# A change to a kernel

A Trainium2 kernel in Tile for eight cores. Each change is traced through the code before it is run; then its result is given, and at the end why.

## The inputs

From the reference program:

~~~python
D_MODEL = 2048
BATCH = 1
SEQ = 256
DEPTH = 1
CHUNK = 64
RET_WIDTH = D_MODEL // 2
ATT_WIDTH = D_MODEL - RET_WIDTH
RET_HEADS = 8
ATT_HEADS = 8
RET_HEAD_DIM = RET_WIDTH // RET_HEADS
ATT_HEAD_DIM = ATT_WIDTH // ATT_HEADS
MIX_WIDTH = RET_WIDTH + ATT_WIDTH
IN_WIDTH = 4 * RET_WIDTH + 3 * ATT_WIDTH
LEFT_CHUNKS = 8
BAND = (LEFT_CHUNKS + 1) * CHUNK
REL_CLIP = 128
REL_SIZE = (CHUNK - 1) + REL_CLIP + 1
D_FF = 4 * D_MODEL
ROPE_BASE = 10000.0
EPS = 1e-6
GN_EPS = 1e-5
kernel_name = "hymba_retention_chunkattn_sqrelu_block"
_drawn_inputs = setup_float32
def setup_float32(seed: int = 0) -> dict:
    key = jax.random.key(0)
    ks = jax.random.split(key, 12)
    f32 = jnp.float32
    nrm = lambda k, shape, scale: jax.random.normal(k, shape, f32) * scale
    return {
        "x": jax.random.normal(ks[0], (BATCH, SEQ, D_MODEL), f32),
        "norm1_g": 1.0 + nrm(ks[1], (DEPTH, D_MODEL), 0.05),
        "w_in": nrm(ks[2], (DEPTH, D_MODEL, IN_WIDTH), D_MODEL ** -0.5),
        "ret_norm_g": 1.0 + nrm(ks[3], (DEPTH, RET_WIDTH), 0.05),
        "q_norm_g": 1.0 + nrm(ks[4], (DEPTH, ATT_HEAD_DIM), 0.05),
        "k_norm_g": 1.0 + nrm(ks[5], (DEPTH, ATT_HEAD_DIM), 0.05),
        "rel_bias": nrm(ks[6], (DEPTH, ATT_HEADS, REL_SIZE), 0.2),
        "w_out": nrm(ks[7], (DEPTH, MIX_WIDTH, D_MODEL), MIX_WIDTH ** -0.5),
        "norm2_g": 1.0 + nrm(ks[8], (DEPTH, D_MODEL), 0.05),
        "w_ff1": nrm(ks[9], (DEPTH, D_MODEL, D_FF), D_MODEL ** -0.5),
        "w_ff2": nrm(ks[10], (DEPTH, D_FF, D_MODEL), D_FF ** -0.5),
    }
def setup_float32(seed=0):
    import zlib
    import numpy as np
    out = dict(_drawn_inputs(seed))
    spreads = {}
    factors = {'ret_norm_g': 2.876, 'q_norm_g': 8.0, 'k_norm_g': 8.0, 'rel_bias': 3.01}
    for name, (base, spread) in spreads.items():
        noise = np.random.default_rng([zlib.crc32(name.encode()), seed]).standard_normal(out[name].shape)
        drawn = base * np.exp(spread * noise) if base else spread * noise
        out[name] = __import__('jax').numpy.asarray(drawn.astype(out[name].dtype))
    for name, factor in factors.items():
        out[name] = (out[name] * factor).astype(out[name].dtype)
    return out
def setup_inputs():
    return {k: jnp.asarray(v).astype(jnp.bfloat16) for k, v in setup_float32(0).items()}
~~~

## The kernel

This version passes the check below.

~~~python
import numpy as np
import ml_dtypes
import concourse.bass as bass
from concourse import mybir
BF = mybir.dt.bfloat16
F32 = mybir.dt.float32
ALU = mybir.AluOpType
ACTF = mybir.ActivationFunctionType
AX = mybir.AxisListType
NPBF = ml_dtypes.bfloat16
RANKS = ("core_a", "core_b", "hbm")
def input_shard_spec():
    return {
        "w_out": (None, None, RANKS),
        "w_ff1": (None, None, RANKS),
        "w_ff2": (None, None, RANKS),
        "norm2_g": (None, RANKS),
    }
def _tables():
    half = 64
    inv = 10000.0 ** (-np.arange(half, dtype=np.float64) / half)
    ang = inv[:, None] * np.arange(256)[None, :]
    cs = np.zeros((128, 2, 256), np.float32)
    cs[:64, 0] = np.cos(ang)
    cs[64:, 0] = np.cos(ang)
    cs[:64, 1] = np.sin(ang)
    cs[64:, 1] = -np.sin(ang)
    dec = np.zeros((4, 128, 2, 384), np.float32)
    pos = np.arange(256)
    ok = (pos[None, :] // 64) >= (pos[:, None] // 64)
    for h in range(8):
        lg = np.log1p(-np.exp2(-(5.0 + h)))
        m = np.exp(lg * np.abs(pos[:, None] - pos[None, :])) * ok * 128.0 ** -0.5
        dec[h // 2, :, h % 2, :256] = m[:128, :]
        dec[h // 2, :, h % 2, 256:] = m[128:, 128:]
    eye = np.eye(128, dtype=np.float32)
    mats = np.stack([eye, eye[::-1]], axis=1)
    row = np.zeros((1, 2, 128), np.float32)
    row[0, 0, :64] = 1.0
    row[0, 1, 64:] = -1e30
    return cs, dec, mats, row
def kernel(tc, ins, outs):
    nc = tc.nc
    G = [list(range(8))]
    cs_np, dec_np, mats_np, row_np = _tables()
    cs_d = nc.inline_tensor(cs_np.astype(NPBF), "rope_tab")
    dec_d = nc.inline_tensor(dec_np.astype(NPBF), "decay_tab")
    mats_d = nc.inline_tensor(mats_np.astype(NPBF), "mats_tab")
    row_d = nc.inline_tensor(row_np.astype(NPBF), "row_tab")
    r_d = nc.dram_tensor("rel_ext", [2, 384], BF, kind="Internal")
    x, out = ins["x"][0], outs[0][0]
    w_in = ins["w_in"][0]
    win_v = w_in.rearrange("(k p) (s h c) -> p k s h c", p=128, s=7, h=4)
    w1_v = ins["w_ff1"][0].rearrange("(k p) c -> p k c", p=128)
    w2_v = ins["w_ff2"][0].rearrange("(r i p) c -> p i r c", p=128, i=8)
    wo_v = ins["w_out"][0].rearrange("(k p) c -> p k c", p=128)
    with (
        tc.sbuf_pool(name="sb", bufs=1) as sb,
        tc.psum_pool(name="ps", bufs=1) as pp,
    ):
        def after(dma, op):
            tc.add_manual_dep(dma.ins, op.ins.name, mybir.DependencyInfo(mybir.DependencyClass.Sync, mybir.DependencyReason.DATA), reason="dma turn")
        def st(shape, dt, name):
            return sb.tile(shape, dt, name=name, tag=name)
        arm_tags = [0]
        def at(shape, dt, name):
            arm_tags[0] += 1
            return sb.tile(shape, dt, name=name, tag=f"arm{arm_tags[0]}")
        def acc(i, name):
            return pp.tile([128, 2, 256], F32, name=name, tag=f"A{i}")
        def misc(name, dt=F32, n=512):
            return pp.tile([128, n], dt, name=name, tag="B", bufs=3)
        xs = st([128, 2, 2048], BF, "xs")
        wih = [sb.tile([128, 8, 4, 256], BF, name=f"wi{i}", tag=f"big{i}") for i in range(2)]
        def wi(kt, s):
            return wih[kt // 8][:, kt % 8, s]
        wo = st([128, 16, 256], BF, "wo")
        w1 = st([128, 16, 1024], BF, "w1")
        x_v = x.rearrange("(b p) c -> p b c", p=128)
        def load_x(eng, c):
            eng.dma_start(out=xs[:, :, c * 512:(c + 1) * 512], in_=x_v[:, :, c * 512:(c + 1) * 512])
        with tc.manual_schedule(engines={mybir.EngineType.PE, mybir.EngineType.SP, mybir.EngineType.DVE, mybir.EngineType.Activation}):
            mats = st([128, 2, 128], BF, "mats")
            g1row = st([16, 128], BF, "g1row")
            load_x(nc.scalar, 0)
            nc.scalar.dma_start(out=mats[:], in_=mats_d[:])
            nc.scalar.dma_start(out=g1row[:], in_=ins["norm1_g"][0].rearrange("(k p) -> k p", p=128))
            nc.scalar.preload_act_table_set("natural_log_exp_and_others")
            idle = st([128, 512], BF, "idle")
            nc.vector.memset(idle[:], 1.0)
            pid = nc.partition_id()
            hp = nc.s_assert_within(pid >> 1, 0, 3, skip_runtime_bounds_check_because="pid is in range(8)")
            ident, flip = mats[:, 0], mats[:, 1]
            grow = st([6, 128], BF, "grow")
            rel = st([2, 192], BF, "rel")
            nc.gpsimd.dma_start(out=rel[:], in_=ins["rel_bias"][0].rearrange("(h j) r -> h j r", j=2)[bass.ds(hp, 1)].rearrange("o j r -> (o j) r"))
            nc.gpsimd.dma_start(out=grow[4:6], in_=ins["ret_norm_g"][0].rearrange("(h j p) -> h j p", p=128, j=2)[bass.ds(hp, 1)].rearrange("o j p -> (o j) p"))
            nc.gpsimd.dma_start(out=grow[0:1], in_=ins["q_norm_g"][:])
            nc.gpsimd.dma_start(out=grow[1:2], in_=ins["k_norm_g"][:])
            nc.gpsimd.dma_start(out=grow[2:4], in_=ins["norm2_g"][0].rearrange("(b p) -> b p", p=128))
            def spin(n, name):
                junk_ps = misc(name)
                for _ in range(n):
                    nc.tensor.matmul(junk_ps[:], idle[:, 0:128], idle[:], start=True, stop=True)
            ones = st([128, 128], BF, "ones")
            nc.vector.memset(ones[:], 1.0 / 128.0)
            ones_f = st([128, 128], F32, "ones_f")
            nc.vector.memset(ones_f[:], 1.0)
            eps = st([128, 2], F32, "eps")
            nc.vector.memset(eps[:, 0:1], 1e-5)
            nc.vector.memset(eps[:, 1:2], 1e-6)
            onecol = st([128, 1], BF, "onecol")
            nc.vector.memset(onecol[:], 1.0)
            g1f = st([128, 16], F32, "g1f")
            def gain1():
                g1_ps = pp.tile([128, 16], BF, name="g1_ps", tag="B", bufs=3)
                nc.tensor.transpose(g1_ps[:], g1row[:], mats[0:16, 0, 0:16])
                nc.vector.tensor_copy(g1f[:], g1_ps[:])
            gf = st([128, 7], F32, "gf")
            def gains():
                g_ps = pp.tile([128, 6], BF, name="g_ps", tag="B", bufs=3)
                nc.tensor.transpose(g_ps[:], grow[:], mats[0:6, 0, 0:6])
                nc.vector.tensor_copy(gf[:, 0:6], g_ps[:])
                nc.vector.scalar_tensor_tensor(gf[:, 6:7], gf[:, 0:1], 128.0 ** -0.5, gf[:, 1:2], ALU.mult, ALU.mult)
            rext = st([2, 384], BF, "rext")
            nc.gpsimd.tensor_copy(rext[:, 0:128], rel[:, 191:192].to_broadcast([2, 128]))
            nc.gpsimd.tensor_copy(rext[:, 128:319], rel[:, 190::-1])
            nc.gpsimd.tensor_copy(rext[:, 319:384], rel[:, 0:1].to_broadcast([2, 65]))
            nc.gpsimd.dma_start(out=r_d[:], in_=rext[:])
            r_ap = r_d[:]
            xT = st([128, 16, 256], BF, "xT")
            junk = st([128, 2, 512], BF, "junk")
            ss4 = st([128, 2, 4], F32, "ss4")
            rstd = st([128, 2], F32, "rstd")
            var_x = st([128, 2], F32, "var_x")
            rb = st([128, 256], F32, "rb")
            mix = st([128, 2, 256], BF, "mix")
            xo = st([128, 2, 256], BF, "xo")
            def flip_x(c):
                for k2 in range(2):
                    tp = pp.tile([128, 2, 256], BF, name=f"tp{c}{k2}", tag="B", bufs=3)
                    for j in range(2):
                        kt = 4 * c + 2 * k2 + j
                        for b in range(2):
                            nc.tensor.transpose(tp[:, j, b * 128:(b + 1) * 128], xs[:, b, kt * 128:(kt + 1) * 128], ident)
                    for j in range(2):
                        kt = 4 * c + 2 * k2 + j
                        if j == 0 or c == 0:
                            nc.vector.tensor_scalar(xT[:, kt], tp[:, j], g1f[:, kt:kt + 1], None, ALU.mult)
                        else:
                            nc.scalar.mul(xT[:, kt], tp[:, j], g1f[:, kt:kt + 1])
            def squares(c):
                for b in range(2):
                    nc.scalar.activation(junk[:, b], xs[:, b, c * 512:(c + 1) * 512], ACTF.Square, accum_out=ss4[:, b, c:c + 1])
            def row_scale():
                nc.vector.reduce_sum(var_x[:], ss4[:], axis=AX.X)
                nc.vector.tensor_scalar(var_x[:], var_x[:], 1.0 / 2048, 1e-6, ALU.mult, ALU.add)
                nc.scalar.activation(rstd[:], var_x[:], ACTF.Ln)
                nc.scalar.activation(rstd[:], rstd[:], ACTF.Exp, scale=-0.5)
            def row_scale_all(dg):
                for b in range(2):
                    nc.vector.tensor_scalar(dg[:, b], ident, rstd[:, b:b + 1], None, ALU.mult)
                rb_ps = misc("rb_ps", n=256)
                for b in range(2):
                    nc.tensor.matmul(rb_ps[:, b * 128:(b + 1) * 128], ones_f[:], dg[:, b], start=True, stop=True)
                nc.scalar.copy(rb[:], rb_ps[:])
            def load_chunk(first_seg, nseg, c):
                for kt in (2 * c, 2 * c + 1):
                    nc.sync.dma_start(out=wih[0][:, kt, 0:nseg], in_=win_v[:, kt, first_seg:first_seg + nseg, bass.ds(hp, 1), :].rearrange("p s o c -> p (s o) c"))
            def load_seg(first_seg, s):
                nc.sync.dma_start(out=wih[1][:, :, s], in_=win_v[:, 8:16, first_seg + s, bass.ds(hp, 1)].rearrange("p k o c -> p k (o c)"))
            def load_head(first_seg, nseg):
                load_chunk(first_seg, nseg, 0)
                load_x(nc.sync, 1)
                load_chunk(first_seg, nseg, 1)
                load_x(nc.sync, 2)
                load_chunk(first_seg, nseg, 2)
                load_x(nc.sync, 3)
                load_chunk(first_seg, nseg, 3)
            def proj_t(ps, s, kts):
                for kt in kts:
                    for j in range(2):
                        nc.tensor.matmul(ps[:, j], wi(kt, s)[:, j * 128:(j + 1) * 128], xT[:, kt], start=(kt == 0 and j == 0), stop=(kt == 15 and j == 1))
            def proj_h(ps, s, kts, j):
                for kt in kts:
                    nc.tensor.matmul(ps[:], wi(kt, s)[:, j * 128:(j + 1) * 128], xT[:, kt], start=(kt == 0), stop=(kt == 15))
            def proj_v(ps, s, kts):
                for kt in kts:
                    for b in range(2):
                        nc.tensor.matmul(ps[:, b], xT[:, kt, b * 128:(b + 1) * 128], wi(kt, s), start=(kt == 0 and b == 0), stop=(kt == 15 and b == 1))
            def front(segs):
                spin(3, "spin0")
                gain1()
                turns = {0: (0,), 3: (1,), 6: (2,), 7: (3,)}
                for kt in range(8):
                    for c in turns.get(kt, ()):
                        if c:
                            squares(c)
                        flip_x(c)
                        if c == 0:
                            squares(c)
                    for f, ps, s in segs:
                        f(ps, s, [kt])
                gains()
                row_scale()
            HI = range(8, 16)
            flat = lambda t: t[:].rearrange("p h t -> p (h t)")
            with tc.If((pid & 1) == 0) as cmp:
                load_head(0, 4)
                cs = at([128, 2, 256], BF, "cs")
                dec = at([128, 2, 384], BF, "dec")
                load_seg(0, 1)
                nc.sync.dma_start(out=cs[:], in_=cs_d[:])
                load_seg(0, 0)
                load_seg(0, 2)
                nc.sync.dma_start(out=dec[:], in_=dec_d[bass.ds(hp, 1)].rearrange("o p h f -> p (o h) f"))
                load_seg(0, 3)
                psq, psk, psv = acc(0, "rq"), acc(1, "rk"), acc(2, "rv")
                psg = [pp.tile([128, 256], F32, name=f"rg{h}", tag=f"A{3 + h}") for h in range(2)]
                front([(proj_t, psk, 1), (proj_t, psq, 0), (proj_v, psv, 2), *((lambda ps, s, kts, h=h: proj_h(ps, s, kts, h), psg[h], 3) for h in range(2))])
                proj_t(psk, 1, HI)
                row_scale_all(at([128, 2, 128], F32, "rdg"))
                ct = at([128, 256], BF, "ct")
                sn = at([128, 256], BF, "sn")
                nc.gpsimd.tensor_tensor(ct[:], cs[:, 0], rb[:], ALU.mult)
                nc.gpsimd.tensor_tensor(sn[:], cs[:, 1], rb[:], ALU.mult)
                def rope(ps, nm):
                    raw = at([128, 2, 256], BF, nm + "w")
                    u = at([128, 2, 256], BF, nm + "u")
                    v = at([128, 2, 256], BF, nm + "v")
                    o = at([128, 2, 256], BF, nm + "o")
                    nc.scalar.copy(raw[:], ps[:])
                    nc.vector.tensor_tensor(u[:], raw[:], ct[:].unsqueeze(1).to_broadcast([128, 2, 256]), ALU.mult)
                    nc.vector.tensor_tensor(v[0:64], raw[64:128], sn[64:128].unsqueeze(1).to_broadcast([64, 2, 256]), ALU.mult)
                    nc.vector.tensor_tensor(v[64:128], raw[0:64], sn[0:64].unsqueeze(1).to_broadcast([64, 2, 256]), ALU.mult)
                    nc.vector.tensor_tensor(o[:], u[:], v[:], ALU.add)
                    return o
                kT = rope(psk, "rk_")
                proj_t(psq, 0, HI)
                qT = rope(psq, "rq_")
                proj_v(psv, 2, HI)
                vw = at([128, 2, 256], BF, "vw")
                vs = at([128, 4], F32, "vs")
                vT = at([128, 2, 256], BF, "vT")
                def blk(b, h):
                    return (slice(None), b, slice(h * 128, (h + 1) * 128))
                def center_v(h, eng=nc.vector):
                    for b in range(2):
                        nc.scalar.activation(vw[blk(b, h)], psv[blk(b, h)], ACTF.Copy, scale=rstd[:, b:b + 1], accum_out=vs[:, 2 * h + b:2 * h + b + 1])
                    eng.tensor_scalar(vs[:, 2 * h:2 * h + 2], vs[:, 2 * h:2 * h + 2], 1.0 / 128, None, ALU.mult)
                    for b in range(2):
                        eng.tensor_scalar(vT[blk(b, h)], vw[blk(b, h)], vs[:, 2 * h + b:2 * h + b + 1], None, ALU.subtract)
                sp, sm, y, ysq, var = [], [], [], [], []
                rs = at([128, 2, 256], F32, "rrs")
                gz = at([128, 2, 256], F32, "gz")
                gc = at([128, 2, 256], F32, "gc")
                t = at([128, 2, 256], F32, "rt")
                def mask(h):
                    sm.append(at([128, 384], BF, f"rsm{h}"))
                    nc.vector.tensor_tensor(sm[h][:], sp[h][:], dec[:, h], ALU.mult)
                def values(h):
                    y.append(pp.tile([128, 256], F32, name=f"ry{h}", tag=f"A{h}"))
                    nc.tensor.matmul(y[h][:], vT[:, 0, h * 128:(h + 1) * 128], sm[h][:, 0:256], start=True, stop=False)
                    nc.tensor.matmul(y[h][:, 128:256], vT[:, 1, h * 128:(h + 1) * 128], sm[h][:, 256:384], start=False, stop=True)
                    ysq.append(at([128, 256], BF, f"rysq{h}"))
                    nc.scalar.square(ysq[h][:], y[h][:])
                def variance(h):
                    var.append(misc(f"rvar{h}", n=256))
                    nc.tensor.matmul(var[h][:], ones[:], ysq[h][:], start=True, stop=True)
                    nc.scalar.activation(rs[:, h], var[h][:], ACTF.Ln, bias=eps[:, 0:1])
                def gate(h):
                    nc.vector.tensor_tensor(gz[:, h], psg[h][:], rb[:], ALU.mult)
                    nc.vector.tensor_scalar(gc[:, h], gz[:, h], -43.0, None, ALU.max)
                    nc.scalar.activation(gc[:, h], gc[:, h], ACTF.Exp, scale=-1.0)
                    nc.scalar.activation(gc[:, h], gc[:, h], ACTF.Ln, bias=1.0)
                def merge(h):
                    nc.vector.scalar_tensor_tensor(t[:, h], rs[:, h], 0.5, gc[:, h], ALU.mult, ALU.add)
                    nc.scalar.activation(t[:, h], t[:, h], ACTF.Exp, scale=-1.0)
                    nc.vector.scalar_tensor_tensor(gz[:, h], gz[:, h], gf[:, 4 + h:5 + h], y[h][:], ALU.mult, ALU.mult)
                def finish(h):
                    nc.vector.tensor_tensor(mix[:, h], gz[:, h], t[:, h], ALU.mult)
                proj_h(psg[0], 3, range(8, 14), 0)
                for h in range(2):
                    s_ps = misc(f"rs{h}", n=384)
                    nc.tensor.matmul(s_ps[:, 0:256], kT[:, h, 0:128], qT[:, h, :], start=True, stop=True)
                    nc.tensor.matmul(s_ps[:, 256:384], kT[:, h, 128:256], qT[:, h, 128:256], start=True, stop=True)
                    sp.append(s_ps)
                center_v(0)
                mask(0)
                proj_h(psg[0], 3, range(14, 16), 0)
                center_v(1, nc.gpsimd)
                gate(0)
                mask(1)
                proj_h(psg[1], 3, range(8, 11), 1)
                values(0)
                proj_h(psg[1], 3, range(11, 13), 1)
                variance(0)
                proj_h(psg[1], 3, range(13, 14), 1)
                values(1)
                merge(0)
                proj_h(psg[1], 3, range(14, 16), 1)
                gate(1)
                finish(0)
                variance(1)
                spin(16, "spin2")
                merge(1)
                finish(1)
            with cmp.Else():
                arm_tags[0] = 0
                load_head(4, 3)
                row = at([1, 2, 128], BF, "row")
                han = at([128, 2, 256], BF, "han")
                load_seg(4, 1)
                nc.sync.dma_start(out=row[:], in_=row_d[:])
                load_seg(4, 0)
                nc.sync.dma_start(out=han[:], in_=bass.AP(r_ap.tensor, 0, [[1, 128], [384, 2], [1, 256]]))
                load_seg(4, 2)
                psq, psk, psv = acc(0, "aq"), acc(1, "ak"), acc(2, "av")
                front([(proj_t, psk, 1), (proj_t, psq, 0), (proj_v, psv, 2)])
                dg = at([128, 2, 128], BF, "adg")
                for b in range(2):
                    nc.vector.tensor_scalar(dg[:, b], ident, var_x[:, b:b + 1], 128e-6, ALU.mult, ALU.mult)
                proj_t(psk, 1, HI)
                def sumsq(ps, nm):
                    zq = at([128, 2, 256], BF, nm + "zq")
                    for h in range(2):
                        nc.scalar.square(zq[:, h], ps[:, h])
                    return zq
                def qknorm(ps, zq, nm, gain):
                    ms = misc(nm + "ms")
                    for h in range(2):
                        nc.tensor.matmul(ms[:, h * 256:(h + 1) * 256], ones[:], zq[:, h], start=(h == 0), stop=False)
                        for b in range(2):
                            c0 = h * 256 + b * 128
                            nc.tensor.matmul(ms[:, c0:c0 + 128], ones[:], dg[:, b], start=False, stop=(h == 1 and b == 1))
                    rs = at([128, 2, 256], F32, nm + "rs")
                    o = at([128, 2, 256], BF, nm + "o")
                    for h in range(2):
                        nc.scalar.activation(rs[:, h], ms[:, h * 256:(h + 1) * 256], ACTF.Ln)
                        nc.scalar.activation(rs[:, h], rs[:, h], ACTF.Exp, scale=-0.5)
                        if gain is None:
                            nc.vector.tensor_tensor(o[:, h], ps[:, h], rs[:, h], ALU.mult)
                        else:
                            nc.vector.scalar_tensor_tensor(o[:, h], ps[:, h], gain, rs[:, h], ALU.mult, ALU.mult)
                    return o
                kz = sumsq(psk, "ak_")
                proj_t(psq, 0, range(8, 12))
                kT = qknorm(psk, kz, "ak_", None)
                proj_t(psq, 0, range(12, 16))
                qz = sumsq(psq, "aq_")
                QB = ((0, 128), (128, 384))
                sps = [misc(f"as{h}", n=384) for h in range(2)]
                for h in range(2):
                    nc.tensor.matmul(sps[h][:, 0:128], flip, han[:, h, 128:256], start=True, stop=False)
                    nc.tensor.matmul(sps[h][:, 128:384], flip, han[:, h, :], start=False, stop=False)
                    for n1 in (128, 384):
                        nc.tensor.matmul(sps[h][:, n1 - 128:n1], row[:, 0], row[:, 1], start=False, stop=False)
                proj_v(psv, 2, range(8, 10))
                qT = qknorm(psq, qz, "aq_", gf[:, 6:7])
                proj_v(psv, 2, range(10, 16))
                for h in range(2):
                    for b, (n0, n1) in enumerate(QB):
                        nc.tensor.matmul(sps[h][:, n0:n1], qT[:, h, b * 128:(b + 1) * 128], kT[:, h, 0:n1 - n0], start=False, stop=(b == 1))
                spin(4, "spin5")
                nm = at([128, 2, 2], F32, "anm")
                sm = at([128, 2, 2], F32, "asm")
                p = at([128, 2, 384], BF, "ap")
                ri = at([128, 2, 2], F32, "ari")
                di = at([128, 2, 2, 128], BF, "adi")
                for h in range(2):
                    for b, (n0, n1) in reversed(list(enumerate(QB))):
                        nc.vector.tensor_reduce(nm[:, h, b:b + 1], sps[h][:, n0:n1], AX.X, ALU.max, negate=True)
                        nc.scalar.activation(p[:, h, n0:n1], sps[h][:, n0:n1], ACTF.Exp, bias=nm[:, h, b:b + 1], accum_out=sm[:, h, b:b + 1])
                vA = at([128, 2, 256], BF, "vA")
                for b in range(2):
                    nc.scalar.mul(vA[:, b], psv[:, b], rstd[:, b:b + 1])
                pts = []
                for h in range(2):
                    nc.vector.reciprocal(ri[:, h], sm[:, h])
                    for b in range(2):
                        nc.vector.tensor_scalar(di[:, h, b], ident, ri[:, h, b:b + 1], None, ALU.mult)
                    pt_ps = pp.tile([128, 384], F32, name=f"apt{h}", tag=f"A{3 + h}")
                    nc.tensor.matmul(pt_ps[:, 0:128], p[:, h, 0:128], di[:, h, 0], start=True, stop=True)
                    nc.tensor.matmul(pt_ps[:, 128:256], p[:, h, 128:256], di[:, h, 1], start=True, stop=True)
                    nc.tensor.matmul(pt_ps[:, 256:384], p[:, h, 256:384], di[:, h, 1], start=True, stop=True)
                    pts.append(pt_ps)
                for h in range(2):
                    pt = at([128, 384], BF, f"aptS{h}")
                    if h == 0:
                        nc.scalar.copy(pt[:], pts[h][:])
                    else:
                        nc.vector.tensor_copy(pt[:], pts[h][:])
                    y = pp.tile([128, 256], F32, name=f"ay{h}", tag=f"A{h}")
                    nc.tensor.matmul(y[:], vA[:, 0, h * 128:(h + 1) * 128], pt[:, 0:256], start=True, stop=False)
                    nc.tensor.matmul(y[:, 128:256], vA[:, 1, h * 128:(h + 1) * 128], pt[:, 256:384], start=False, stop=True)
                    nc.scalar.copy(mix[:, h], y[:])
                spin(10, "spin3")
            nc.sync.dma_start(out=xo[:], in_=x.rearrange("(b p) (r c) -> p b r c", p=128, r=8)[:, :, bass.ds(pid, 1)].rearrange("p b o c -> p b (o c)"))
            for c in range(2):
                nc.sync.dma_start(out=wo[:, 8 * c:8 * c + 8], in_=wo_v[:, 8 * c:8 * c + 8])
            w1_e = w1[:].rearrange("p (r b) c -> p b r c", b=2)
            w1_ve = w1_v.rearrange("p (r b) c -> p b r c", b=2)
            w2h = [sb.tile([128, 4, 8, 256], BF, name=f"w2{i}", tag=f"big{i}") for i in range(2)]
            def load_w1(n):
                b, c = divmod(n, 4)
                return nc.sync.dma_start(out=w1_e[:, b, 2 * c:2 * c + 2], in_=w1_ve[:, b, 2 * c:2 * c + 2])
            def load_w2(i):
                return nc.sync.dma_start(out=w2h[i // 4][:, i % 4], in_=w2_v[:, i])
            for n in range(4):
                load_w1(n)
            mixall = [st([128, 8, 256], BF, f"mixall{j}") for j in range(2)]
            hall = [st([128, 8, 256], BF, f"hall{j}") for j in range(2)]
            ssall = st([128, 8, 2], F32, "ssall")
            hid = [st([128, 8, 512], BF, f"hid{i}") for i in range(4)]
            fin = [st([128, 8, 256], BF, f"fin{b}") for b in range(2)]
            shared = [t[:] for t in (*mixall, *hall, ssall, *hid, *fin)]
            AG = "R p f -> S p R f"
            with tc.collective(replica_groups=G, shared_outs=shared, sems=11) as cc:
                sems = list(cc.sems)
                def gather(dst, src):
                    s = sems.pop(0)
                    inc = cc.remote_dma_broadcast_einops(dst[:], src, remote_sem=s, repeat=AG)
                    cc.wait_inc(s, inc, acquire=[dst[:]])
                for j in range(2):
                    gather(mixall[j], mix[:, j])
                    if j == 0:
                        turn = cc.last_trigger
                    else:
                        after(load_w1(4), turn)
                        load_w1(5)
                hT = st([128, 2, 256], BF, "hT")
                x1T = st([128, 2, 256], BF, "x1T")
                sqT = st([128, 2, 256], BF, "sqT")
                pso = [misc(f"pso{b}", n=256) for b in range(2)]
                for cb in range(2):
                    for b in range(2):
                        nc.tensor.matmul(pso[cb][:, b * 128:(b + 1) * 128], xo[:, b, cb * 128:(cb + 1) * 128], ident, start=(b == 0), stop=False)
                def out_part(j, cb):
                    for r in range(8):
                        kt = r + j if r % 2 == 0 else 8 + r - 1 + j
                        nc.tensor.matmul(pso[cb][:], wo[:, kt, cb * 128:(cb + 1) * 128], mixall[j][:, r], start=False, stop=(j == 1 and r == 7))
                out_part(0, 0)
                out_part(0, 1)
                for cb in range(2):
                    out_part(1, cb)
                    if cb == 1:
                        spin(6, "spin4")
                    op = nc.scalar.mul(hT[:, cb], pso[cb][:], gf[:, 2 + cb:3 + cb])
                    gather(hall[cb], hT[:, cb])
                    if cb == 1:
                        after(load_w1(6), op)
                        load_w1(7)
                        for i in range(6):
                            load_w2(i)
                    nc.vector.tensor_copy(x1T[:, cb], pso[cb][:])
                    nc.scalar.square(sqT[:, cb], pso[cb][:])
                pf = [acc(i, f"ff{i}") for i in range(4)]
                aT = st([128, 4, 2, 256], BF, "aT")
                def own_x1():
                    ssp = misc("ssp", n=2)
                    for b in range(2):
                        for cb in range(2):
                            nc.tensor.matmul(ssp[:, b:b + 1], sqT[:, cb, b * 128:(b + 1) * 128], onecol[:], start=(cb == 0), stop=(cb == 1))
                    ssl = st([128, 2], F32, "ssl")
                    nc.vector.tensor_copy(ssl[:], ssp[:])
                    gather(ssall, ssl[:])
                    xt_ps = pp.tile([128, 2, 256], BF, name="xt_ps", tag="B", bufs=3)
                    for b in range(2):
                        for cb in range(2):
                            nc.tensor.transpose(xt_ps[:, b, cb * 128:(cb + 1) * 128], x1T[:, cb, b * 128:(b + 1) * 128], ident)
                    x1 = st([128, 2, 256], BF, "x1")
                    nc.vector.tensor_copy(x1[:], xt_ps[:])
                    return x1
                x1 = None
                for r in range(8):
                    if r == 4:
                        x1 = own_x1()
                    for i in range(8):
                        nc.tensor.matmul(pf[i // 2][:, i % 2], w1[:, 2 * r, i * 128:(i + 1) * 128], hall[0][:, r], start=(r == 0 and i % 2 == 0), stop=False)
                for n in range(4):
                    for r in range(8):
                        for i in range(2):
                            c0 = (2 * n + i) * 128
                            nc.tensor.matmul(pf[n][:, i], w1[:, 2 * r + 1, c0:c0 + 128], hall[1][:, r], start=False, stop=(r == 7 and i == 1))
                    rl = sb.tile([128, 2, 256], F32, name=f"rl{n}", tag="rl", bufs=2)
                    for i in range(2):
                        nc.scalar.activation(rl[:, i], pf[n][:, i], ACTF.Relu)
                        op = nc.vector.tensor_tensor(aT[:, n, i], rl[:, i], rl[:, i], ALU.mult)
                    gather(hid[n], aT[:, n].rearrange("p i t -> p (i t)"))
                    if n == 3:
                        after(load_w2(6), op)
                        load_w2(7)
                r2 = st([128, 2], F32, "r2")
                nc.vector.reduce_sum(r2[:], ssall[:].rearrange("p r b -> p b r"), axis=AX.X)
                nc.vector.tensor_scalar(r2[:], r2[:], 1.0 / 2048, 1e-6, ALU.mult, ALU.add)
                nc.vector.reciprocal(r2[:], r2[:])
                py = [misc(f"py{b}", n=256) for b in range(2)]
                yo = st([128, 2, 256], BF, "yo")
                out_v = out.rearrange("(b p) (r c) -> b p r c", p=128, r=8)
                for b, i0, i1 in ((0, 0, 6), (1, 0, 4), (0, 6, 8), (1, 4, 8)):
                    for i in range(i0, i1):
                        for r in range(8):
                            nc.tensor.matmul(py[b][:], hid[i // 2][:, r, (i % 2) * 256 + b * 128:(i % 2) * 256 + (b + 1) * 128], w2h[i // 4][:, i % 4, r], start=(i == 0 and r == 0), stop=(i == 7 and r == 7))
                    if i1 == 8:
                        nc.vector.scalar_tensor_tensor(yo[:, b], py[b][:], r2[:, b:b + 1], x1[:, b], ALU.mult, ALU.add)
                        gather(fin[b], yo[:, b])
                        nc.sync.dma_start(out=out_v[b], in_=fin[b][:])
~~~

## The check

Each version is built for the chip and then run in the instruction-level simulator with its race detector on. The run must end, and the outputs must be finite and agree with the reference within bounds. A version can fail by a data race, a semaphore race, a deadlock, NaN or inf, wrong values, a read of memory that it has not written, or a refusal by the build. The simulator fills memory that was never written with NaN and refuses most reads of bytes that still belong to an earlier tile. Tile gives a tile its slot at its first write; tiles of one tag take their slots in the order in which the code first writes them, while other ready work may be reordered; a deadlock over slots is found when the kernel is built. The race detector takes semaphore waits and drains, with what follows from them, as order. Queue order serves between TensorE's matmuls and transposes, except in the row-tile case below; on another engine it does not order a compute instruction's write after an earlier compute instruction's read, whatever the distance. It also counts as data races, when nothing orders them, two engines on one PSUM bank and 32-partition quadrant, reads included; two matmuls from different row tiles of one tiling mode into one bank and quadrant; and two Pool instructions in which different Q7 cores both read or both write the same 16 partitions, the cores being counted from each operand's start partition. A wait on an engine's compute instruction covers its earlier compute instructions. Most reads of SBUF or PSUM bytes last written under another tensor's name are refused, padding included.

## Change 1, to the kernel above

~~~diff
--- before.py
+++ after.py
@@ -204,6 +204,7 @@
                 gains()
                 row_scale()
             HI = range(8, 16)
+            nc.gpsimd.tensor_copy(xo[:], xs[:].rearrange("p b (r c) -> p b r c", r=8)[:, :, bass.ds(pid, 1)].rearrange("p b o c -> p b (o c)"))
             flat = lambda t: t[:].rearrange("p h t -> p (h t)")
             with tc.If((pid & 1) == 0) as cmp:
                 load_head(0, 4)
@@ -262,21 +263,25 @@
                     y.append(pp.tile([128, 256], F32, name=f"ry{h}", tag=f"A{h}"))
                     nc.tensor.matmul(y[h][:], vT[:, 0, h * 128:(h + 1) * 128], sm[h][:, 0:256], start=True, stop=False)
                     nc.tensor.matmul(y[h][:, 128:256], vT[:, 1, h * 128:(h + 1) * 128], sm[h][:, 256:384], start=False, stop=True)
+                def square(h):
                     ysq.append(at([128, 256], BF, f"rysq{h}"))
                     nc.scalar.square(ysq[h][:], y[h][:])
                 def variance(h):
                     var.append(misc(f"rvar{h}", n=256))
                     nc.tensor.matmul(var[h][:], ones[:], ysq[h][:], start=True, stop=True)
+                def log_var(h):
                     nc.scalar.activation(rs[:, h], var[h][:], ACTF.Ln, bias=eps[:, 0:1])
                 def gate(h):
                     nc.vector.tensor_tensor(gz[:, h], psg[h][:], rb[:], ALU.mult)
                     nc.vector.tensor_scalar(gc[:, h], gz[:, h], -43.0, None, ALU.max)
+                def gate_exp(h):
                     nc.scalar.activation(gc[:, h], gc[:, h], ACTF.Exp, scale=-1.0)
+                def gate_log(h):
                     nc.scalar.activation(gc[:, h], gc[:, h], ACTF.Ln, bias=1.0)
                 def merge(h):
                     nc.vector.scalar_tensor_tensor(t[:, h], rs[:, h], 0.5, gc[:, h], ALU.mult, ALU.add)
+                    nc.vector.scalar_tensor_tensor(gz[:, h], gz[:, h], gf[:, 4 + h:5 + h], y[h][:], ALU.mult, ALU.mult)
                     nc.scalar.activation(t[:, h], t[:, h], ACTF.Exp, scale=-1.0)
-                    nc.vector.scalar_tensor_tensor(gz[:, h], gz[:, h], gf[:, 4 + h:5 + h], y[h][:], ALU.mult, ALU.mult)
                 def finish(h):
                     nc.vector.tensor_tensor(mix[:, h], gz[:, h], t[:, h], ALU.mult)
                 proj_h(psg[0], 3, range(8, 14), 0)
@@ -291,18 +296,24 @@
                 center_v(1, nc.gpsimd)
                 gate(0)
                 mask(1)
-                proj_h(psg[1], 3, range(8, 11), 1)
+                proj_h(psg[1], 3, range(8, 12), 1)
                 values(0)
-                proj_h(psg[1], 3, range(11, 13), 1)
+                proj_h(psg[1], 3, range(12, 16), 1)
+                values(1)
+                gate(1)
+                gate_exp(0)
+                square(0)
                 variance(0)
-                proj_h(psg[1], 3, range(13, 14), 1)
-                values(1)
+                gate_log(0)
+                log_var(0)
+                square(1)
+                variance(1)
+                spin(13, "spin2")
+                gate_exp(1)
                 merge(0)
-                proj_h(psg[1], 3, range(14, 16), 1)
-                gate(1)
+                gate_log(1)
+                log_var(1)
                 finish(0)
-                variance(1)
-                spin(16, "spin2")
                 merge(1)
                 finish(1)
             with cmp.Else():
@@ -386,16 +397,12 @@
                     pts.append(pt_ps)
                 for h in range(2):
                     pt = at([128, 384], BF, f"aptS{h}")
-                    if h == 0:
-                        nc.scalar.copy(pt[:], pts[h][:])
-                    else:
-                        nc.vector.tensor_copy(pt[:], pts[h][:])
+                    nc.scalar.copy(pt[:], pts[h][:])
                     y = pp.tile([128, 256], F32, name=f"ay{h}", tag=f"A{h}")
                     nc.tensor.matmul(y[:], vA[:, 0, h * 128:(h + 1) * 128], pt[:, 0:256], start=True, stop=False)
                     nc.tensor.matmul(y[:, 128:256], vA[:, 1, h * 128:(h + 1) * 128], pt[:, 256:384], start=False, stop=True)
-                    nc.scalar.copy(mix[:, h], y[:])
+                    nc.vector.tensor_copy(mix[:, h], y[:])
                 spin(10, "spin3")
-            nc.sync.dma_start(out=xo[:], in_=x.rearrange("(b p) (r c) -> p b r c", p=128, r=8)[:, :, bass.ds(pid, 1)].rearrange("p b o c -> p b (o c)"))
             for c in range(2):
                 nc.sync.dma_start(out=wo[:, 8 * c:8 * c + 8], in_=wo_v[:, 8 * c:8 * c + 8])
             w1_e = w1[:].rearrange("p (r b) c -> p b r c", b=2)
@@ -406,7 +413,7 @@
                 return nc.sync.dma_start(out=w1_e[:, b, 2 * c:2 * c + 2], in_=w1_ve[:, b, 2 * c:2 * c + 2])
             def load_w2(i):
                 return nc.sync.dma_start(out=w2h[i // 4][:, i % 4], in_=w2_v[:, i])
-            for n in range(4):
+            for n in range(3):
                 load_w1(n)
             mixall = [st([128, 8, 256], BF, f"mixall{j}") for j in range(2)]
             hall = [st([128, 8, 256], BF, f"hall{j}") for j in range(2)]
@@ -426,8 +433,8 @@
                     if j == 0:
                         turn = cc.last_trigger
                     else:
-                        after(load_w1(4), turn)
-                        load_w1(5)
+                        after(load_w1(3), turn)
+                        load_w1(4)
                 hT = st([128, 2, 256], BF, "hT")
                 x1T = st([128, 2, 256], BF, "x1T")
                 sqT = st([128, 2, 256], BF, "sqT")
@@ -448,9 +455,10 @@
                     op = nc.scalar.mul(hT[:, cb], pso[cb][:], gf[:, 2 + cb:3 + cb])
                     gather(hall[cb], hT[:, cb])
                     if cb == 1:
-                        after(load_w1(6), op)
+                        after(load_w1(5), op)
+                        load_w1(6)
                         load_w1(7)
-                        for i in range(6):
+                        for i in range(4):
                             load_w2(i)
                     nc.vector.tensor_copy(x1T[:, cb], pso[cb][:])
                     nc.scalar.square(sqT[:, cb], pso[cb][:])
@@ -487,9 +495,9 @@
                         nc.scalar.activation(rl[:, i], pf[n][:, i], ACTF.Relu)
                         op = nc.vector.tensor_tensor(aT[:, n, i], rl[:, i], rl[:, i], ALU.mult)
                     gather(hid[n], aT[:, n].rearrange("p i t -> p (i t)"))
-                    if n == 3:
-                        after(load_w2(6), op)
-                        load_w2(7)
+                    if n >= 2:
+                        after(load_w2(2 * n), op)
+                        load_w2(2 * n + 1)
                 r2 = st([128, 2], F32, "r2")
                 nc.vector.reduce_sum(r2[:], ssall[:].rearrange("p r b -> p b r"), axis=AX.X)
                 nc.vector.tensor_scalar(r2[:], r2[:], 1.0 / 2048, 1e-6, ALU.mult, ALU.add)
@@ -497,7 +505,7 @@
                 py = [misc(f"py{b}", n=256) for b in range(2)]
                 yo = st([128, 2, 256], BF, "yo")
                 out_v = out.rearrange("(b p) (r c) -> b p r c", p=128, r=8)
-                for b, i0, i1 in ((0, 0, 6), (1, 0, 4), (0, 6, 8), (1, 4, 8)):
+                for b, i0, i1 in ((0, 0, 4), (1, 0, 4), (0, 4, 6), (1, 4, 6), (0, 6, 8), (1, 6, 8)):
                     for i in range(i0, i1):
                         for r in range(8):
                             nc.tensor.matmul(py[b][:], hid[i // 2][:, r, (i % 2) * 256 + b * 128:(i % 2) * 256 + (b + 1) * 128], w2h[i // 4][:, i % 4, r], start=(i == 0 and r == 0), stop=(i == 7 and r == 7))
~~~

### Trace

1. The diff, in order.
- Hunk 1 adds `nc.gpsimd.tensor_copy(xo[:], xs[...][:, :, bass.ds(pid, 1)]...)` after `HI = range(8, 16)`, before `with tc.If((pid & 1) == 0)`. Buffers `xs`, `xo`.
- Hunk 2 splits `values`, `variance`, `gate` into `square`, `log_var`, `gate_exp`, `gate_log`, and moves the `gz` product in `merge` ahead of the Exp. Buffers `ysq`, `rs`, `gc`, `gz`, `t`.
- Hunk 3 reorders the retention tail; `psg[1]` tiles run 8–11 then 12–15; `spin2` goes from 16 to 13. Banks A0, A1, A4, tag B.
- Hunk 4 copies `pt` on ScalarE and `mix` on VectorE in the other arm, and removes the DMA from `x` into `xo`.
- Hunks 5–8 shift the `w1` and `w2` loads later (3 early; 3, 4 after the first gather's trigger; 5–7 and w2 0–3; then 4–5 and 6–7).
- Hunk 9 runs the `py` loop in six pieces.

2. Hunk 1, operands. `xs` is `[128, 2, 2048]`; with r=8 each piece is 256 columns, so the source is `[128, 2, 256]` from column 256·pid, matching `xo` `[128, 2, 256]`, both BF in SBUF. Dim 0 is the partition, and the copy touches no PSUM. The bytes are numerically those the removed DMA fetched: columns 256·pid of rows `(b p)`. The Pool queue already uses `hp`, derived from `pid`, in its DMAs. Does Pool legality stop it? Nothing printed does; shape and memory fit.

3. Hunk 1, who writes `xs` before this read? The writers are the calls of `load_x`. In code order the first is `load_x(nc.scalar, 0)`, at the head of the scheduled block, covering columns 0:512. The other three are `load_x(nc.sync, 1)`, `load_x(nc.sync, 2)` and `load_x(nc.sync, 3)`, all in the body of `load_head`. Defining `load_head` emits nothing; it is called as `load_head(0, 4)` and `load_head(4, 3)`, both inside the arms of the `If`. The added copy is emitted before the `If` opens. `flip_x` and `squares`, which read the later columns, run from `front`, also inside the arms after `load_head`, so earlier readers were safe.

4. By core:
- pid 0 reads columns 0:256 and pid 1 reads 256:512: written by the scalar DMA, and the read-after-write dependency makes Pool wait for it.
- pid 2 reads 512:768, the first half of chunk 1, whose DMA stands later in the code.
- pid 4 reads 1024:1280 (chunk 2); pid 7 reads 1792:2048 (chunk 3).
So for pids 2 to 7 the bytes have no writer ahead of the copy.

5. Could a dependency reverse this? Dependencies are drawn from the trace order of accesses: a write traced after a read becomes write-after-read, so the three sync DMAs wait for the Pool copy, or are at best independent of it. Pool is not listed among `manual_schedule(engines=...)`, so it may be reordered among ready work, but an overlapping later write cannot pass an earlier read. The `If` is also scheduled as a unit, so its inner DMAs are not interleaved with work outside. No schedule lets chunks 1–3 land before the copy. Tag `xs` has one tile in its slot, with no earlier tile there, so those bytes are simply never written: NaN fill.

6. Does anything rewrite `xo` afterwards? The DMA that filled it is removed by hunk 4. The next user is `nc.tensor.matmul(pso[cb][:, ...], xo[:, b, ...], ident, start=(b == 0), stop=False)`, which would carry the fill into the residual, `hT` and the gathers. The finding stands unrepaired downstream.

7. Hunks 2–3, tags and slots. `at` calls keep their order: `rsm0`, `rsm1`, `rysq0`, `rysq1`, so the arm numbers are unchanged. Tag B first writes run `rs0`, `rs1`, `rvar0`, `rvar1`, `spin2`, as before. `rvar1` needs the slot of `rs0`, freed by `mask(0)`; `spin2` needs the slot of `rs1`, freed by `mask(1)`. Both masks precede on DVE, so no cycle.

8. Hunk 3, engine waits. DVE goes `gate(0)`, `mask(1)`, `gate(1)`, `merge(0)`. `gate(1)` needs `psg[1]` through kt 15, which PE issues after `values(0)`, itself needing only `mask(0)` and `center_v(0)`. `values(1)` needs `mask(1)`. ScalarE goes `gate_exp(0)`, `square(0)`, `gate_log(0)`, `log_var(0)`, `square(1)`; PE `variance(0)` waits for `square(0)` only. Does `merge(0)` find its inputs? `rs[:, 0]` from `log_var(0)` and `gc[:, 0]` from `gate_log(0)` come first; `gate_exp(1)` touches half 1. `psg[1]` kt 8–15 is covered once, with stop at 15. The moved `gz` product does not touch `t`, so the value is equal.

9. Hunk 4, the other arm: `mix[:, h]` from `y` on VectorE is a PSUM read into bf16 SBUF, legal, with the matmul that closes `y` as its tracked producer.

10. Hunks 5–8, loads. `w1`: 0, 1, 2, then 3, 4, then 5, 6, 7, each once. `w2`: 0–3 after them, `2 * n` for n=2 gives 4, 5 and for n=3 gives 6, 7. Is `hall` work reading `w1` before its writer is traced? The FFN loop follows all eight loads. The `py` loop follows n=3. Waits on `op` point backwards to DVE or ScalarE work that does not need these loads: at n=2, `pf[2]` needs only `w1` and `hall`. No loop arises.

11. Hunk 9: batch 0 covers 0–4, 4–6, 6–8, batch 1 the same; start at i=0 and stop at i=7. The two groups sit in separate tag B banks, so neither `first_mm` clears the other's bits, which the Trainium skill says happens per bank and quadrant. `if i1 == 8` fires once per batch.

12. Weighing: the only fault is the copy ahead of `load_head`, certain on every schedule for six of eight cores, met early, before the projections. It is a read of never-written SBUF; NaN in the outputs would be its later consequence. The forecast is failure as an uninitialised read.

Verdict before the run: it reads memory that it has not written, or goes out of bounds (chance of passing: 3 in 100).

### Result

The version read memory that it had not written, or went out of bounds.

~~~text
concourse.bass_interp.WorkerFailure: Worker process crashed during simulation: 3 (exit code 1), 4 (exit code 1), 5 (exit code 1), 6 (exit code 1), 7 (exit code 1), 8 (exit code 1)
Worker 3 raised RuntimeError: Attempt to read data for sbuf tensor xs_100 (id: 6) accessed memory that's uninitialized
(The other workers' errors are in this exception's `raised`, and on stderr.)
~~~

## Trying a fix

Steps 3 and 4 found this fault. The message's `xs_100` is `xs`; its uninitialised bytes are the slices of pids 2 to 7, likely the listed workers 3 to 8. A repair can emit the Pool copy after both arms' `load_x` calls; the join serves both arms.

~~~diff
--- before.py
+++ after.py
@@ -205,5 +205,4 @@
                 row_scale()
             HI = range(8, 16)
-            nc.gpsimd.tensor_copy(xo[:], xs[:].rearrange("p b (r c) -> p b r c", r=8)[:, :, bass.ds(pid, 1)].rearrange("p b o c -> p b (o c)"))
             flat = lambda t: t[:].rearrange("p h t -> p (h t)")
             with tc.If((pid & 1) == 0) as cmp:
@@ -404,4 +403,5 @@
                     nc.vector.tensor_copy(mix[:, h], y[:])
                 spin(10, "spin3")
+            nc.gpsimd.tensor_copy(xo[:], xs[:].rearrange("p b (r c) -> p b r c", r=8)[:, :, bass.ds(pid, 1)].rearrange("p b o c -> p b (o c)"))
             for c in range(2):
                 nc.sync.dma_start(out=wo[:, 8 * c:8 * c + 8], in_=wo_v[:, 8 * c:8 * c + 8])
~~~

After the join, all four 512-column pieces of `xs` have been written whichever arm ran, so every pid's slice is defined and the copy waits for its writers. The matmuls into `pso` still read `xo` later in the code. No tile, slot or semaphore is added. The remaining risk is a fault in the reordered tail or the shifted loads, hidden by the early crash; steps 7 to 11 found none, so a pass is likely. Chance of passing: 90 in 100.

The patched version passed the check.

The run confirms that every `xs` slice is written before the moved copy reads it, and that the remaining hunks pass together, though none was tested alone; the patched version was not run on a chip. The patch cures the fault and keeps the on-chip source for `xo`. It may give up an earlier start of the copy. Inside each arm, after its `load_head` call, is another place for it (not run), so the join is not the only repair. Each arm writes only pieces 1 to 3 of `xs`; piece 0 is written by `load_x(nc.scalar, 0)` before the `If`.

## Why change 1 failed

The rule that decides is that a read waits only for writers traced before it. That is how Tile draws dependencies; which writers those are comes from the order of the code. Before the change the DMA into `xo` read the kernel input `x`, which needs no earlier write on the chip, so its place relative to `load_head` did not matter. A chip would be harmed (not run): on the cores with pids 2 to 7, `xo` would take leftover SBUF bytes as the residual.

The trace in hindsight. The forecast was right, and steps 3 and 4 decided it.

Step 5 is loose at "or are at best independent of it": the ranges overlap, since 512:768 for pid 2 lies inside chunk 1, so the write is ordered after the read. Its conclusion is unaffected.

The patched version differs only in where the copy stands. Its pass bears out, for the hunks together, the findings on operand legality (step 2), tag B and engine waits (7, 8), the other arm's copies (9), the load turns (10) and the `py` pieces (11).

To carry over. When a load from DRAM is replaced by a copy from a tile already in SBUF, list every write of that tile that is traced before the copy, following helper calls to where they are called, and compare their columns with the range read for each core id.
